# A change to a kernel

A Trainium2 kernel in Tile. Each change is traced through the code before it is run; then its result is given, and at the end why.

## The inputs

From the reference program:

~~~python
D_MODEL = 1024
BATCH = 1
SEQ = 1024
DEPTH = 1
CHUNK = 64
LEFT_CHUNKS = 8
BAND = (LEFT_CHUNKS + 1) * CHUNK
ATT_HEADS = 8
ATT_HEAD_DIM = 64
ATT_WIDTH = ATT_HEADS * ATT_HEAD_DIM
MAX_REL_DIST = 128
SGU_CHUNK = 128
SGU_GROUPS = 4
SGU_WIDTH = 512
SGU_GROUP_DIM = SGU_WIDTH // SGU_GROUPS
N_BRANCHES = 2
IN_WIDTH = 3 * ATT_WIDTH + 2 * SGU_WIDTH + N_BRANCHES * D_MODEL
D_FF = -(-(8 * D_MODEL) // (3 * 256)) * 256
EPS = 1e-6
kernel_name = "hybrid_chunk_attn_sgu_block"
_first_inputs = setup_inputs
_narrow_inputs = setup_inputs
~~~

The reference program's inputs, by name, type and shape:

~~~text
x: float32 [1, 1024, 1024]
norm_mix: float32 [1, 1024]
w_in: float32 [1, 1024, 4608]
att_rel_bias: float32 [1, 8, 257]
sgu_norm_gain: float32 [1, 512]
sgu_norm_bias: float32 [1, 512]
sgu_w: float32 [1, 4, 128, 128]
sgu_b: float32 [1, 4, 128]
w_br_att: float32 [1, 512, 1024]
w_br_sgu: float32 [1, 512, 1024]
b_gate: float32 [1, 2, 1024]
w_out: float32 [1, 1024, 1024]
norm_ffn: float32 [1, 1024]
w_ffn_in: float32 [1, 1024, 5632]
w_ffn_out: float32 [1, 2816, 1024]
norm_final: float32 [1024]
~~~

## The kernel

This version passes the check below. Parts that the changes do not touch are left out, as marked.

~~~python
from contextlib import ExitStack
from itertools import chain
import numpy as np
import concourse.bass as bass
import concourse.tile as tile
from concourse import mybir
from concourse._compat import with_exitstack
from concourse.masks import make_identity
F32 = mybir.dt.float32
F32R = mybir.dt.float32r
AF = mybir.ActivationFunctionType
OP = mybir.AluOpType
P = 128
D = 1024
S = 1024
KB = D // P
HALF = 512
NT = S // P
HEADS = 8
DH = 64
PAIRS = HEADS // 2
BANDT = 5
GROUPS = 4
DFF = 2816
FB = DFF // P
PARTS = 3
LAST = FB - 6 * PARTS
TAKE_F = (0, 2, 1, 2, 0, 2, 3, 2, 2, 4, 2, 1)
TAKE_G = (0, 2, 1, 1, 1, 3, 2, 2, 2, 2, 2, 1, 1, 1, 1, 1, 1, 2, 1, 1, 2, 0, 3)
EARLY = (0, 0, 0, 2, 2, 0, 0)
POOL_LO = (0, 2, 6)
SUMS = (0, 0, 1, 2, 2, 2, 0, 1, 3, 3, 1, 0, 1, 0, 0, 0, 0, 0, 0, 0)
LAZY = (0, 0, 1, 1, 1, 1, 1, 1, 1, 1, 1, 1, 1, 1, 1, 1, 1, 1, 1, 1)
TAKE = (2, 2, 1, 1, 1, 1, 1, 1, 1, 1, 1, 1, 1, 1, 1, 1, 1, 1, 1, 1)
LOW_G = ((0, 1, 1, 1, 0, 1, 0, 1, 1, 1, 0, 1, 0, 1, 1, 1, 0, 1, 0, 1, 1), (1, 0, 0, 0, 0, 1, 1, 0, 1, 0, 0, 1, 0, 0, 1, 0, 1, 1, 0, 0, 1))
SHARES = (((4, 5), (4, 4)), ((4, 3), (4, 4)), ((4, 3), (6, 4)), ((4, 4), (3, 3)))
WAKE = 18
SUM_AT, SPREAD_AT = 12, 8
EPS = 1e-6
NEG = -1e30
GELU_A = 0.044715
GELU_C = 0.7978845608028654
@with_exitstack
def encoder_block(ctx: ExitStack, tc: tile.TileContext, xT, w_in, w_v, w_vs, w_att, w_sgu, w_out,
                  w_ffn_in, w_ffn_out, rel, sgu_wT, sgu_rows, sgu_b, vecs, out):
    nc = tc.nc
    PSUM = bass.MemoryType.PSUM
    const = ctx.enter_context(tc.tile_pool(name="const", bufs=1))
    slots = ctx.enter_context(tc.tile_pool(name="slots", bufs=36))
    wpool = ctx.enter_context(tc.tile_pool(name="wpool", bufs=2))
    tmps = ctx.enter_context(tc.tile_pool(name="tmps", bufs=4))
    small = ctx.enter_context(tc.tile_pool(name="small", bufs=4))
    dram = ctx.enter_context(tc.tile_pool(name="dram", bufs=1, space=bass.MemoryType.DRAM))
    mixer = ctx.enter_context(ExitStack())
    more = mixer.enter_context(tc.tile_pool(name="more", bufs=4))
    ps_d = ctx.enter_context(tc.tile_pool(name="ps_d", bufs=2, space=PSUM))
    banks = ctx.enter_context(ExitStack())
    ps_w = banks.enter_context(tc.tile_pool(name="ps_w", bufs=1, space=PSUM))
    ctx.enter_context(tc.manual_schedule())
    def slot(name, shape=(P, S), dt=F32, pool=slots):
        return pool.tile(list(shape), dt, name=name, tag="slot")
    def tmp(name):
        return tmps.tile([P, HALF], F32, name=name, tag="tmp")
    halves = (slice(0, HALF), slice(HALF, S))
    psum = {"wide": ps_w, "dense": [(ps_d, "dense", 2)], "n": 0}
    def dense_ps(name):
        pools = psum["dense"]
        psum["n"] += 1
        pool, tag, bufs = pools[psum["n"] % len(pools)]
        return pool.tile([P, HALF], F32, name=name, tag=tag, bufs=bufs)
    def wide_ps(name, tag, shape=(P, S)):
        if psum["wide"] is None:
            return dense_ps(name)
        return psum["wide"].tile(list(shape), F32, name=name, tag=tag, bufs=1 + (tag == "v"))
    units = []
    def block(name, src, cols, keep=None, lo_engine=None):
        units.append(dict(name=name, src=src, cols=cols, keep=keep, lo_engine=lo_engine))
        return units[-1]
    state = {"dma": 0, "split": 0, "current": None, "due": None}
    def two_slots(name, pool=slots):
        return [slot(f"{name}_{part}", dt=F32R, pool=pool) for part in ("hi", "lo")]
    def hi_lo_slot(name):
        t = slot(name, (P, 2, HALF), F32R)
        return t[:, 0], t[:, 1]
    def weight_parts(name, pool=wpool):
        return [pool.tile([P, D], F32R, name=f"{name}_{part}", tag=part) for part in ("hi", "lo")]
    def dma_to(n):
        while state["dma"] < min(n, len(units)):
            u = units[state["dma"]]
            u["raw"] = wpool.tile([P, u["cols"]], F32, name=u["name"] + "_raw", tag="raw")
            nc.sync.dma_start(u["raw"], u["src"])
            state["dma"] += 1
# ... lines 93 to 105 left out
    def split_to(n):
        while state["split"] < min(n, len(units)):
            drain(state["current"] or split_unit(D))
    def split_some():
        if state["current"] is None and state["split"] < min(state["due"], len(units)):
            state["current"] = split_unit(HALF)
        if state["current"] is not None:
            next(state["current"], 0)
    def split_soon(n):
        if state["due"] is None:
            split_to(n)
        else:
            state["due"] = n
    def begin(u):
        n = units.index(u)
        split_to(n + 1)
        dma_to(n + 3)
        split_soon(n + 2)
    def split(dst, src, lo_engine=None):
        hi, lo = dst
        nc.scalar.copy(hi, src)
        (lo_engine or nc.gpsimd).tensor_tensor(out=lo, in0=src, in1=hi.bitcast(F32), op=OP.subtract)
    def passes(u, k, rhs):
        hi, lo = rhs
        wh, wl = u["hi"][:, k * P:(k + 1) * P], u["lo"][:, k * P:(k + 1) * P]
        return ((wh, hi), (wh, lo), (wl, hi))
    def half_unit(u, rhs, s, ps):
        kc = len(rhs)
        for k in range(kc):
            for i, (w, x) in enumerate(passes(u, k, rhs[k])):
                nc.tensor.matmul(ps, w, x[:, s], start=k == 0 and i == 0, stop=k == kc - 1 and i == 2)
                yield
    def put_low(low):
        engine, lo, src, hi = low.pop(0)
        engine.tensor_tensor(out=lo, in0=src, in1=hi, op=OP.subtract)
    def multiply(ps, weights, blocks, first):
        wh, wl = weights
        last = len(blocks) - 1
        for k, (hi, lo) in enumerate(blocks):
            ws = slice(k * P, (k + 1) * P)
            for n, (w, x) in enumerate(((wh, hi), (wh, lo), (wl, hi))):
                nc.tensor.matmul(ps, w[:, ws], x, start=first and k == 0 and n == 0, stop=k == last and n == 2,
                                 skip_group_check=True)
    pending = []
    def late_ops(keep, n=None):
        while len(pending) > keep and n != 0:
            if next(pending[0], 0) == 0:
                pending.pop(0)
            elif n is not None:
                n -= 1
    def dense(u, rhs, evac):
        begin(u)
        for half in range(2):
            ps = dense_ps(f"{u['name']}_{half}")
            s = slice(half * HALF, (half + 1) * HALF)
            late_ops(1)
            yield from half_unit(u, rhs, s, ps)
            if half:
                split_soon(units.index(u) + 3)
            ops = evac(half, s, ps)
            if ops is not None:
                pending.append(ops)
    def take(gen, n):
        for _ in range(n):
            if next(gen, 0) == 0:
                return
    def drain(*gens):
        for g in gens:
            for _ in g:
                pass
# ... lines 176 to 191 left out
    vec = const.tile([P, 40], F32, name="vec")
    nc.sync.dma_start(vec, vecs)
    g_mix, g_ffn, g_fin, b_gate = vec[:, 0:8], vec[:, 8:16], vec[:, 16:24], vec[:, 24:40]
    ident = const.tile([P, P], F32, name="ident")
    make_identity(nc, ident)
    ones = const.tile([P, 1], F32, name="ones")
    nc.gpsimd.memset(ones, 1.0)
    minus_half = const.tile([P, NT], F32, name="minus_half")
    nc.gpsimd.memset(minus_half, -0.5)
    def inverse_rms(name, ss, n):
        a = small.tile([P, n], F32, name=name + "_a", tag="rms_a")
        y = small.tile([P, n], F32, name=name + "_y", tag="rms_y")
        t = small.tile([P, n], F32, name=name + "_t", tag="rms_t")
        nc.vector.tensor_scalar(a, ss, 1.0 / D, EPS, op0=OP.mult, op1=OP.add)
        return newton(y, a, t)
    def newton(y, a, t):
        nc.gpsimd.tensor_tensor(out=y, in0=a, in1=minus_half[:, :a.shape[1]], op=OP.pow)
        nc.vector.scalar_tensor_tensor(t, y, -0.5, y, op0=OP.mult, op1=OP.mult)
        nc.vector.tensor_tensor(out=t, in0=t, in1=a, op=OP.mult)
        nc.vector.scalar_tensor_tensor(y, t, 1.5, y, op0=OP.add, op1=OP.mult)
        return y
    def sum_features(name, acc, n, tag="v"):
        ps = wide_ps(name, tag, (P, HALF if tag == "v" else S))
        for i in range(n):
            nc.tensor.matmul(ps[:, i:i + 1], acc[:, i * P:(i + 1) * P], ones, start=True, stop=True)
        return ps[:, :n]
    def spread(cols, ps, n):
        for i in range(n):
            nc.tensor.transpose(ps[:, i * P:(i + 1) * P], cols[:, i:i + 1].to_broadcast([P, P]), ident)
    xg = []
    acc = slot("acc")
    def load_x(k, parts=1):
        x.append(slot(f"x{k}"))
        xg.append((slot(f"xh{k}", dt=F32R), slot(f"xl{k}", dt=F32R)))
        for s in halves if parts == 2 else (slice(0, S),):
            nc.sync.dma_start(x[k][:, s], xT[k * P:(k + 1) * P, s])
            yield 1
            hi, lo = (part[:, s] for part in xg[k])
            nc.scalar.activation(hi, x[k][:, s], AF.Copy, scale=g_mix[:, k:k + 1])
            nc.vector.scalar_tensor_tensor(lo, x[k][:, s], g_mix[:, k:k + 1], hi.bitcast(F32),
                                           op0=OP.mult, op1=OP.subtract)
    def square_x(k):
        q = acc if k == 0 else slot(f"xq{k}")
        if k in POOL_SQUARES:
            nc.gpsimd.tensor_tensor(out=q, in0=x[k], in1=x[k], op=OP.mult)
        else:
            nc.scalar.activation(q, x[k], AF.Square)
        if k:
            nc.vector.tensor_tensor(out=acc, in0=acc, in1=q, op=OP.add)
    def load_first(c0, c1):
        s = slice(c0 * P, c1 * P)
        for u in (qw[0], kw[0]):
            if c0 == 0:
                for part in ("raw", "hi", "lo"):
                    u[part] = wpool.tile([P, D], F32 if part == "raw" else F32R, name=u["name"] + part, tag=part)
            nc.sync.dma_start(u["raw"][:, s], u["src"][:, s])
        yield 1
        for u in (qw[0], kw[0]):
            hi, lo, raw = (u[part][:, s] for part in ("hi", "lo", "raw"))
            nc.scalar.copy(hi, raw)
            nc.gpsimd.tensor_tensor(out=lo, in0=raw, in1=hi.bitcast(F32), op=OP.subtract)
    awake = wide_ps("awake", "s")[:, :P]
    warm = small.tile([P, 1], F32, name="warm", tag="warm", bufs=1)
    nc.scalar.activation(warm, ones, AF.Square)
    POOL_SQUARES = (2, 3)
# ... lines 257 to 274 left out
    for _ in range(WAKE):
# ... lines 276 to 283 left out
    def project(ps, pieces, t):
        for k in range(KB):
            u, i = pieces[k // 2], k % 2
            wh, wl = (u[part][:, i * HALF:(i + 1) * HALF] for part in ("hi", "lo"))
            hi, lo = (x[:, t * P:(t + 1) * P] for x in xg[k])
            for n, (a, b) in enumerate(((hi, wh), (hi, wl), (lo, wh))):
                nc.tensor.matmul(ps, a, b, start=k == 0 and n == 0, stop=k == KB - 1 and n == 2)
                yield
# ... lines 292 to 295 left out
    rstd_tok = const.tile([P, NT], F32, name="rstd_tok")
    def head_operands(j):
        return {n: slot(f"{n}{j}", dt=F32R) for n in ("qa", "qb", "ka", "kb", "kl")}
    def q_evac(o):
        def evac(half, s, ps):
            t = tmp("qt")
            nc.vector.scalar_tensor_tensor(t, ps, DH ** -0.5, rstd[:, s], op0=OP.mult, op1=OP.mult)
            yield 1
            nc.scalar.copy(o["qa"][:DH, s], t[:DH])
            yield 1
            nc.scalar.copy(o["qb"][DH:, s], t[DH:])
            yield 1
            nc.gpsimd.tensor_tensor(out=o["qa"][DH:, s], in0=t[:DH], in1=o["qa"][:DH, s].bitcast(F32), op=OP.subtract)
            nc.gpsimd.tensor_tensor(out=o["qb"][:DH, s], in0=t[DH:], in1=o["qb"][DH:, s].bitcast(F32), op=OP.subtract)
        return evac
# ... lines 311 to 355 left out
    def load_bias(h):
        b = apool.tile([P, band], F32, name=f"bias{h}", tag="bias", bufs=3)
        nc.sync.dma_start(b[:, 3 * P:], rel[h])
        biases[h] = b
    def fill_bias(h):
        b = biases[h]
        nc.scalar.copy(b[:, :3 * P], b[:, 3 * P:3 * P + 1].to_broadcast([P, 3 * P]))
        nc.gpsimd.memset(b[DH:, :64], NEG)
        nc.gpsimd.memset(b[:DH, band - 64:], NEG)
    steps = [(2 * j + n, (t + 4 * n) % NT) for j in range(PAIRS) for t in range(NT) for n in range(2)]
    live = {}
    def scores(i):
# ... lines 368 to 373 left out
        parts = 2 if nb == BANDT else 1
# ... lines 375 to 381 left out
        p = apool.tile([P, band], F32, name=f"p{i}", tag="p")
        low, tot, inv = (small.tile([P, 1], F32, name=f"{n}{i}", tag=n) for n in ("low", "tot", "inv"))
# ... lines 384 to 389 left out
    def exponents(i):
        e = live[i]
        nc.scalar.activation(e["p"], e["p"], AF.Exp, bias=e["low"], scale=-1.0, accum_out=e["tot"])
        nc.vector.reciprocal(e["inv"], e["tot"])
        nc.vector.tensor_scalar(e["p"], e["p"], e["inv"], None, op0=OP.mult)
    pairs = {}
    def turn(i):
# ... lines 397 to 402 left out
        if t % 2 == 0:
            pairs[h] = apool.tile([P, 2, band], F32R, name=f"pth{i}", tag="pth")
        hi = pairs[h][:, t % 2]
        lo = apool.tile([P, band], F32R, name=f"ptl{i}", tag="ptl")
# ... lines 407 to 413 left out
        hi, lo = e["pt"]
# ... lines 415 to 443 left out
    def put_values(i):
        h, t = steps[i]
        if t % 2 == 0:
            return
        ps = outs.pop(h)
        r = slice((h % 2) * DH, (h % 2) * DH + DH)
        dst = att[h // 2][r, (t - 1) * P:(t + 1) * P]
        low = apool.tile([P, 2 * P], F32, name=f"low{i}", tag="low", bufs=1)[:DH]
        nc.scalar.copy(low, ps[DH:])
        nc.vector.tensor_tensor(out=dst, in0=ps[:DH], in1=low, op=OP.add)
    def project_pair(j):
        qk[j] = head_operands(j)
        yield from dense(qw[j], xg, q_evac(qk[j]))
        yield from dense(kw[j], xg, k_evac(qk[j]))
    def gelu_ops(x):
        a = tmp("gelu")
        def cubic():
            nc.scalar.activation(a, x, AF.Square)
            yield 1
            nc.vector.tensor_scalar(a, a, GELU_A, 1.0, op0=OP.mult, op1=OP.add)
            yield 1
            nc.gpsimd.tensor_tensor(out=a, in0=a, in1=x, op=OP.mult)
            yield 1
            yield 1
        def rest(dst):
            nc.scalar.activation(a, a, AF.Tanh, scale=GELU_C)
            yield 1
            nc.vector.scalar_tensor_tensor(dst, a, 1.0, x, op0=OP.add, op1=OP.mult)
            yield 1
        return cubic, rest
    gu = []
    def project_u(g):
        def evac(half, s, ps):
            if half == 0:
                gu.append(slot(f"gu{g}", pool=more if g < 2 else slots))
            x = tmp("ux")
            nc.vector.tensor_tensor(out=x, in0=ps, in1=rstd[:, s], op=OP.mult)
            yield 1
            cubic, rest = gelu_ops(x)
            yield from cubic()
            yield from rest(gu[g][:, s])
        yield from dense(uw[g], xg, evac)
    early = {}
    def early_gate(b):
        def evac(half, s, ps):
            if half == 0:
                early[b] = slot(f"early{b}", pool=more if b else slots)
            nc.vector.tensor_tensor(out=early[b][:, s], in0=ps, in1=rstd[:, s], op=OP.mult)
            if b:
                gate_of_first(b, s)
        return evac
    def gate_of_first(b, s):
        gate = early[b][:, s]
        nc.scalar.activation(gate, gate, AF.Sigmoid, bias=b_gate[:, KB * b:KB * b + 1])
    with tc.tile_pool(name="apool", bufs=2) as apool:
# ... lines 499 to 542 left out
    late = mixer.enter_context(tc.tile_pool(name="late", bufs=6))
    psum.update(dense=[(ps_d, "dense", 2)] * 2 + [(ps_w, "v", 2)] * 2, n=-1)
    vh = []
    rows = slot("rows", (P, 2, HALF))
# ... lines 547 to 550 left out
    def gate_values():
# ... lines 552 to 556 left out
        agg = small.tile([P, NT, 2], F32, name="agg", tag="agg", bufs=1)
        scale = small.tile([P, NT], F32, name="lnr", tag="lnr", bufs=1)
        rest = {}
        def gelu_end(t):
            y = vh[t // 2][:, t % 2]
            drain(rest.pop(t)(y))
            stats = small.tile([P, 6], F32, name=f"stats{t}", tag="stats")
            nc.vector.bn_stats(stats, y)
            nc.vector.bn_aggr(agg[:, t], stats)
        def deviations(t0, n):
            a, s = (small.tile([P, n], F32, name=f"ln{x}{t0}", tag=f"ln{x}") for x in "as")
            r = scale[:, t0:t0 + n]
            nc.vector.tensor_scalar(a, agg[:, t0:t0 + n, 1], 0.25, EPS, op0=OP.mult, op1=OP.add)
            newton(r, a, s)
            nc.vector.tensor_scalar(r, r, 0.5, None, op0=OP.mult)
        def normalize(t):
            y = vh[t // 2][:, t % 2]
            nc.vector.scalar_tensor_tensor(y, y, agg[:, t, 0:1], rows[:, 0], op0=OP.subtract, op1=OP.mult)
            nc.vector.scalar_tensor_tensor(y, y, scale[:, t:t + 1], rows[:, 1], op0=OP.mult, op1=OP.add)
# ... lines 576 to 602 left out
    def mix_positions(g):
        pair = sgu[g] = two_slots(f"sgu{g}")
        mp = wide_ps(f"mix{g}", "st"[g % 2], (P, NT, P))
        for t in range(NT):
            nc.tensor.matmul(mp[:, t], vh[t // 2][:, t % 2, g * P:(g + 1) * P], mix[:, 0, g], start=True, stop=True)
        for half in range(2):
            s = slice(half * HALF, (half + 1) * HALF)
            m = tmp("mixed")
            nc.vector.tensor_tensor(out=m.rearrange("p (n t) -> p n t", n=4), in0=mp[:, 4 * half:4 * half + 4],
                                    in1=mix[:, 1, g][:, None, :].to_broadcast([P, 4, P]), op=OP.add)
            nc.vector.scalar_tensor_tensor(m, m, 0.5, gu[g][:, s], op0=OP.mult, op1=OP.mult)
            split([d[:, s] for d in pair], m)
    branch = {(b, half): [] for b in range(2) for half in range(2)}
    def of_branch(b, half, j):
        return branch[b, half][j // 2][:, j % 2]
    first_half = [None] * KB
    def split_merged(js):
        for j in js:
            if first_half[j - j % 2] is None:
                tiles = [slot(f"merged{part}{j}", (P, 2, HALF), F32R) for part in ("hi", "lo")]
                for n in range(2):
                    first_half[j - j % 2 + n] = [t[:, n] for t in tiles]
            nc.scalar.copy(first_half[j][0], of_branch(0, 0, j))
        yield 1
        for j in js:
            hi, lo = first_half[j]
            nc.vector.tensor_tensor(out=lo, in0=of_branch(0, 0, j), in1=hi.bitcast(F32), op=OP.subtract)
    def branch_evac(b, j):
        def evac(half, s, ps):
            if j % 2 == 0:
                branch[b, half].append(slot(f"br{b}_{half}_{j}", (P, 2, HALF)))
            dst = of_branch(b, half, j)
            if j:
                nc.scalar.copy(dst, ps)
            else:
                nc.vector.tensor_tensor(out=dst, in0=ps, in1=early[b][:, s], op=OP.mult)
                if b:
                    sum_ = of_branch(0, half, 0)
                    nc.gpsimd.tensor_tensor(out=sum_, in0=sum_, in1=dst, op=OP.add)
        return evac
    right_m, xn, low_m = {}, [], []
    def at(k, half):
        return xn[k][half] if k == KB - 1 else xn[k][:, halves[half]]
    def put_m(name, k, src, tiles, n, engine=nc.vector):
        hi, lo = (t[:, n] for t in tiles)
        right_m.setdefault(name, []).append((hi, lo))
        nc.scalar.copy(hi, src)
        low_m.append((engine, lo, src, hi.bitcast(F32)))
        if len(low_m) > 1:
            put_low(low_m)
    def minus(dst, a, b):
        nc.vector.tensor_tensor(out=dst, in0=a, in1=b, op=OP.subtract)
    def gate_operands():
        raw, tiles = [], None
# ... lines 657 to 659 left out
        def norm(k, s):
            last = k == KB - 1
            dst = tmp("xn7")[:, :] if last and s == halves[1] else raw[k][:, s]
            nc.vector.scalar_tensor_tensor(dst, raw[k][:, s], g_mix[:, k:k + 1], rstd[:, s], op0=OP.mult, op1=OP.mult)
            return dst
# ... lines 665 to 721 left out
        for n, _ in enumerate(dense(bw[0, j], attT, branch_evac(0, j))):
# ... lines 723 to 732 left out
    ps_f = ctx.enter_context(tc.tile_pool(name="ps_f", bufs=6, space=PSUM))
# ... lines 734 to 741 left out
    def load_gate(b, j, half=None):
        if j < KB:
            src = w_in[12 + KB * b + j]
            if b:
                raws_m[b, j, half] = places[:, half]
                nc.sync.dma_start(raws_m[b, j, half], src[:, halves[half]])
            else:
                t = wpool.tile([P, D], F32, name=f"wg{b}_{j}", tag="raw")
                nc.sync.dma_start(t, src)
                raws_m[b, j, 0], raws_m[b, j, 1] = (t[:, s] for s in halves)
    def prepare_m(n):
        while state_m["next"] < min(n, len(order_m)):
# ... lines 754 to 757 left out
            a11, a12, a21, a22 = (raws_m.get((b, j, half)) for b in range(2) for half in range(2))
            def combine(dst, op, x, y):
                nc.vector.tensor_tensor(out=dst, in0=x, in1=y, op=op)
                return dst
            if p == "6":
                live_m[j]["s3"] = combine(late.tile([P, HALF], F32, name=f"s3_{j}", tag="s3", bufs=1), OP.subtract, a11, a21)
# ... lines 764 to 776 left out
    def product_m(i):
        p, j = order_m[i]
        e = live_m[j]
        name, first = (f"p{p}", True) if p in "12" else bank_of[p]
        if first:
            e[name] = dense_ps(f"m{name}_{j}")
        multiply(e[name], [x[:, i % 2 * HALF:(i % 2 + 1) * HALF] for x in parts_m[i // 2]], right_m[moving[p]], first)
    def collect_m(i):
        p, j = order_m[i]
        e = live_m[j]
        def gate(b, x, src):
            nc.scalar.activation(x, src, AF.Sigmoid, bias=b_gate[:, KB * b + j:KB * b + j + 1])
        def op(engine, out, x, y, op):
            engine.tensor_tensor(out=out, in0=x, in1=y, op=op)
        vector, pool = nc.vector, nc.gpsimd if j < KB - 1 else nc.vector
        def whole():
            js = {2: (0, 1), 3: (2, 3), 5: (4, 5), 6: (6,), 7: (7,)}.get(j, ())
            if js:
                yield 1
                yield from split_merged(js)
                for n in js:
                    yield 1
                    dst = of_branch(0, int(n > 3), n % 4)
                    pool.tensor_tensor(out=dst, in0=of_branch(0, 1, n), in1=dst, op=OP.subtract)
        if p == "1":
            e["s"] = of_branch(1, j - 1, 0) if j < 3 else late.tile([P, HALF], F32, name=f"p1_{j}", tag="p1", bufs=1)
# ... lines 803 to 842 left out
        for n, _ in enumerate(dense(bw[1, j], sgu, branch_evac(1, j))):
# ... lines 844 to 855 left out
    def load_w(j):
        pool = wpool if j in (0, 2) else fpool if j in (4, 6) else None
        raws_w[j] = slot(f"wo{j}") if pool is None else pool.tile([P, D], F32, name=f"wo{j}", tag="raw")
        nc.sync.dma_start(raws_w[j], w_out[j])
    def combine_w(r):
        (a11, a12), (a21, a22) = ([raws_w[2 * r + row][:, s] for s in halves] for row in range(2))
        kept_w[r] = slot(f"wo_s{r}", (P, 2, HALF))
        s1, s4 = (kept_w[r][:, n] for n in range(2))
        minus_w[r] = combine(f"wo_s3_{r}", OP.subtract, a11, a21)
        yield 1
        nc.vector.tensor_tensor(out=s1, in0=a21, in1=a22, op=OP.add)
        yield 1
        minus(a11, s1, a11)
        yield 1
        minus(s4, a12, a11)
        yield 1
# ... lines 872 to 887 left out
    def operands_w():
        low, tiles = [], {}
        def put_w(name, k, src):
            if k % 2 == 0:
                tiles[name] = [slot(f"{name}w{x}{k}", (P, 2, HALF), F32R) for x in "hl"]
            hi, lo = (t[:, k % 2] for t in tiles[name])
            right_w.setdefault(name, []).append((hi, lo))
            nc.scalar.copy(hi, src)
            low.append((nc.gpsimd if k == 2 and name != "t2" else nc.vector, lo, src, hi.bitcast(F32)))
            if len(low) > 1:
                put_low(low)
        def m(half, k):
            return of_branch(0, half, k)
        for k in range(4):
            t2 = late.tile([P, HALF], F32, name=f"t2_{k}", tag="s3", bufs=1) if k == 0 else tmp(f"t2_{k}")
# ... lines 903 to 913 left out
    for i, (p, j) in enumerate(order_m):
# ... lines 915 to 923 left out
        for g in pending[:]:
            if next(g, 0) == 0:
                pending.remove(g)
        g = collect_m(i)
        if next(g, 0):
            pending.append(g)
        take(ending, (4, 3, 3, 3, 2, 2)[i] if i < 6 else 0)
    while pending:
        for g in pending[:]:
            if next(g, 0) == 0:
                pending.remove(g)
    mixer.close()
    ffn = ctx.enter_context(ExitStack())
    fpool = ffn.enter_context(tc.tile_pool(name="fpool", bufs=2))
    def ftmp(name):
        return fpool.tile([P, HALF], F32, name=name, tag="ftmp", bufs=6)
    h = []
    h_dram = dram.tile([KB, P, S], F32, name="h_dram")
    act_dram = dram.tile([FB, P, S], F32, name="act_dram")
    def add_squares(acc, x, first, engine):
        if first:
            nc.scalar.activation(acc, x, AF.Square)
            return
        q = tmp("sq")[:, :x.shape[1]]
        nc.scalar.activation(q, x, AF.Square)
        engine.tensor_tensor(out=acc, in0=acc, in1=q, op=OP.add)
    def residual(j):
        if j < KB:
            h.append(slot(f"h{j}"))
            nc.sync.dma_start(h[j], xT[j * P:(j + 1) * P, :])
    def operand(name):
        return [[slot(f"{name}{part}{i}", (P, 2, HALF), F32R) for i in range(2)] for part in "hl"]
    def put(name, k, src, lo_engine):
        split([x[k // 2][:, k % 2] for x in right[name]], src, lo_engine)
    right = {}
    exact = [slot(f"exact{i}", (P, 2, HALF)) for i in range(KB // 2)]
    def normed(k, s, bc, dst):
        nc.vector.scalar_tensor_tensor(dst, h[k][:, s], g_ffn[:, k:k + 1], bc, op0=OP.mult, op1=OP.mult)
    AHEAD = 4
    order = [("1", 0)] + [x for f in range(1, AHEAD) for x in (("1", f), ("2", f - 1))] + [("2", AHEAD - 1)]
    for f in range(FB):
        order += [("5", f)] * (f == 0 or f >= AHEAD) + [("6", f), ("3", f), ("7", f)]
        if f + 1 < AHEAD:
            order += [("5", f + 1), ("4", f)]
        elif f + 1 < FB:
            order += [("1", f + 1), ("4", f), ("2", f + 1)]
        else:
            order += [("4", f)]
    raws, sums, parts, state_f = {}, {}, {}, {"next": 0}
    def load_raw(f, i):
        name = f"f{'gu'[i]}{f}"
        pool = (fpool, wpool)[i if f < 2 else 1 - f % 2]
        t = slot(name) if 2 <= f < AHEAD else pool.tile([P, D], F32, name=name, tag="raw")
        nc.sync.dma_start(t, w_ffn_in[i * FB + f])
        raws.setdefault(f, []).append(t)
    def load_pair(f):
        if f < FB:
            load_raw(f, 0)
            load_raw(f, 1)
    def combine(name, op, x, y):
        t = fpool.tile([P, HALF], F32, name=name, tag="sum", bufs=3)
        nc.vector.tensor_tensor(out=t, in0=x, in1=y, op=op)
        return t
    def prepare_to(n):
        while state_f["next"] < min(n, len(order)):
            i = state_f["next"]
            p, f = order[i]
            if i % 2 == 0:
                parts[i // 2] = weight_parts(f"w{i}", (fpool, fpool, wpool, wpool)[i // 2 % 4])
            (g0, g1), (u0, u1) = ((x[:, :HALF], x[:, HALF:]) for x in (raws[f][0], raws[f][-1]))
            if p == "5":
                src = sums["s1"] = combine(f"s1_{f}", OP.add, u0, u1)
            elif p == "6":
                src = sums["s2"] = combine(f"s2_{f}", OP.subtract, sums["s1"], g0)
            elif p == "3":
                src = combine(f"s4_{f}", OP.subtract, g1, sums["s2"])
            elif p == "7":
                src = combine(f"s3_{f}", OP.subtract, g0, u0)
            else:
                src = {"1": g0, "2": g1, "4": u1}[p]
            c = slice(i % 2 * HALF, (i % 2 + 1) * HALF)
            split([x[:, c] for x in parts[i // 2]], src)
            if (p, f) == ("7", 1):
                load_pair(5)
            if p == "4" and (f == 1 or f > 3):
                load_pair(4 if f == 1 else f + 2)
            state_f["next"] += 1
    acc = [ftmp("acc0"), ftmp("acc1")]
    right_w.update(b11=first_half[:4], b21=first_half[4:])
    lazy = []
    def finish_row(j, half, first=False, last=False):
# ... lines 1015 to 1017 left out
        else:
            q = tmp("sq")
            nc.scalar.activation(q, x, AF.Square)
            if last:
                do_lazy(99)
            lazy.append(lambda: (nc.vector if last else nc.gpsimd).tensor_tensor(out=acc[half], in0=acc[half], in1=q, op=OP.add))
            if last:
                do_lazy(99)
        if half:
            nc.sync.dma_start(h_dram[j], h[j])
    def do_lazy(n):
        for _ in range(min(n, len(lazy))):
            lazy.pop(0)()
    def add_to(j, half, x, engine=nc.vector):
        dst = h[j][:, halves[half]]
        engine.tensor_tensor(out=dst, in0=dst, in1=x, op=OP.add)
    def collect_w(i):
# ... lines 1035 to 1037 left out
        if p == "1":
            x = ftmp(f"p1w{r}")
            nc.scalar.copy(x, ps)
            for row, half in ((1, 0), (0, 1), (1, 1)):
                lazy.append(lambda j=2 * r + row, half=half: add_to(j, half, x, nc.gpsimd))
        elif p == "2":
            add_to(2 * r, 0, ps)
            finish_row(2 * r, 0, r == 0)
        elif p == "6":
            add_to(2 * r, 1, ps)
        elif p == "7":
            add_to(2 * r + 1, 1, ps)
        elif p == "4":
            add_to(2 * r + 1, 0, ps)
            finish_row(2 * r + 1, 0, last=r == 3)
        elif p == "5":
            add_to(2 * r + 1, 1, ps)
            finish_row(2 * r + 1, 1, r == 0)
# ... lines 1056 to 1064 left out
    def first_operands(k):
        if k % 4 == 0:
            right[("b11", "b21")[k // 4]] = operand(("b11", "b21")[k // 4])
        blk = exact[k // 2][:, k % 2]
        normed(k, halves[0], bc, blk)
        put(("b11", "b21")[k // 4], k % 4, blk, nc.gpsimd if k in POOL_LO else nc.vector)
    AHEAD_W = [3] * 14 + [5] * 14
    combining = chain(*(combine_w(r) for r in range(4)))
    STAGE = order_w.index(("5", 0))
    for i, (p, r) in enumerate(order_w):
# ... lines 1075 to 1083 left out
        if n == 3:
            for f in range(AHEAD):
                load_raw(f, 0)
        if n == 6:
# ... lines 1088 to 1095 left out
        if n == 1:
            ps2 = dense_ps("bc2_0")
            spread(cols, ps2, 4)
            bc = ftmp("bc")
            nc.scalar.copy(bc, ps2)
        collect_w(i)
        take(combining, SUMS[i] if i < 20 else 0)
        do_lazy(LAZY[i] if i < 20 else 1)
        take(others_w, TAKE[i] if i < 20 else 9)
        for k in ((), (0,), (1,), (2,), (3,), (4,), (5,), (6, 7))[n] if n >= 0 else ():
            first_operands(k)
    live = {}
    def product(i):
        p, f = order[i]
        e = live.setdefault(f, {})
        name, first = bank_of[p]
        if first:
            e[name] = dense_ps(f"{name}_{f}")
        multiply(e[name], [x[:, i % 2 * HALF:(i % 2 + 1) * HALF] for x in parts[i // 2]],
                 [[x[k // 2][:, k % 2] for x in right[moving[p]]] for k in range(4)], first)
        if i % 2:
            del parts[i // 2]
    def store_act(f, half, x):
        nc.sync.dma_start(act_dram[f][:, halves[half]], x)
    def collect(i):
        p, f = order[i]
        e = live[f]
        if p == "1":
            if f < 2:
                e["sg"] = [ftmp(f"p1_{f}"), ftmp(f"g0_{f}")]
            else:
                t = slot(f"sg{f}", (P, 2, HALF))
                e["sg"] = [t[:, 0], t[:, 1]]
            nc.scalar.copy(e["sg"][0], e["c1"])
        elif p == "2":
            nc.scalar.activation(e["sg"][1], e["c1"], AF.Silu)
        elif p == "5":
            e["p15"] = ftmp(f"p15_{f}")
            nc.scalar.copy(e["p15"], e["c3"])
            nc.gpsimd.tensor_tensor(out=e["p15"], in0=e["p15"], in1=e["sg"][0], op=OP.add)
        elif p == "6":
            e["g"] = tmp(f"g{f}")
            nc.vector.tensor_tensor(out=e["g"], in0=e["c2"], in1=e["sg"][0], op=OP.add)
        elif p == "3":
            nc.vector.tensor_tensor(out=e["g"], in0=e["c3"], in1=e["g"], op=OP.add)
            nc.scalar.activation(e["g"], e["g"], AF.Silu)
        elif p == "7":
            u = tmp(f"u1_{f}")
            nc.vector.tensor_tensor(out=u, in0=e["c2"], in1=e["p15"], op=OP.add)
            nc.vector.tensor_tensor(out=u, in0=u, in1=e["g"], op=OP.mult)
            store_act(f, 1, u)
        else:
            u = tmp(f"u0_{f}")
            nc.vector.tensor_tensor(out=u, in0=e["c2"], in1=e["sg"][0], op=OP.add)
            nc.vector.tensor_tensor(out=u, in0=u, in1=e["sg"][1], op=OP.mult)
            store_act(f, 0, u)
            del live[f]
    b12, t12, b22 = [], [], []
    def at(tiles, k):
        return tiles[k // 2][:, k % 2]
    def fill(tiles, name):
        tiles.extend(slot(f"{name}{i}", (P, 2, HALF)) for i in range(2))
    def other_operands(bc):
        low = []
        def put_later(name, k, src):
            hi, lo = (x[k // 2][:, k % 2] for x in right[name])
            nc.scalar.copy(hi, src)
            low.append((nc.vector if k % 2 else nc.gpsimd, lo, src, hi.bitcast(F32)))
            if len(low) > 1:
                put_low(low)
        fill(b12, "b12")
        fill(t12, "t12")
        right["t1"] = operand("t1")
        for k in range(4):
            normed(k, halves[1], bc, at(b12, k))
            nc.vector.tensor_tensor(out=at(t12, k), in0=at(b12, k), in1=at(exact, k), op=OP.subtract)
            put_later("t1", k, at(t12, k))
            yield 1
        fill(b22, "b22f")
        right["t2"] = operand("t2")
        for k in range(4):
            normed(4 + k, halves[1], bc, at(b22, k))
            nc.vector.tensor_tensor(out=at(t12, k), in0=at(b22, k), in1=at(t12, k), op=OP.subtract)
            put_later("t2", k, at(t12, k))
            yield 1
        right["b22"] = operand("b22")
        for k in range(4):
            put_later("b22", k, at(b22, k))
            yield 1
        for name, tiles, x, y in (("t3", b12, b22, b12), ("t4", exact[2:], exact[2:], t12)):
            right[name] = operand(name)
            for k in range(4):
                nc.vector.tensor_tensor(out=at(tiles, k), in0=at(x, k), in1=at(y, k), op=OP.subtract)
                put_later(name, k, at(tiles, k))
                yield 1
        put_low(low)
    others = iter(())
    last_pair = order.index(("4", FB - 2))
    for i in range(last_pair - 5):
        prepare_to(i + 4)
        product(i)
        collect(i)
        if i == 0:
            load_raw(2, 1)
            load_raw(3, 1)
            cols = inverse_rms("rms2_1", sum_features("ss2_1", acc[1], 4), 4)
        if i == 1:
            bc = dense_ps("bc2_1")
            spread(cols, bc, 4)
            others = other_operands(bc)
        take(others, TAKE_F[i] if i < len(TAKE_F) else 2)
    order_g = [(0, r, p) for p, r in (("1", 0), ("1", 1), ("1", 2), ("2", 0), ("1", 3), ("2", 1), ("2", 2), ("2", 3))]
    order_g += [(c, r, p) for c in range(PARTS) for r in range(4) for p in ("1652734" if c else "65734")]
    fo = [block(f"fo{j}", w_ffn_out[j][:, PARTS * 6 * P:], LAST * P, keep=hi_lo_slot,
                lo_engine=nc.vector if j == 1 else None) for j in range(KB)]
    staged, right_g, act = {}, {}, {}
    W3 = 3 * P
    def stage_act(f):
        staged[f] = slot(f"stage{f}")
        nc.sync.dma_start(staged[f], act_dram[f])
    def operands_g(c):
        low = []
        one, two = ([staged.pop(6 * c + 3 * i + k) for k in range(3)] for i in range(2))
        x = {n: [t[:, halves[h]] for t in ts] for n, ts, h in
             (("b11", one, 0), ("b12", one, 1), ("b21", two, 0), ("b22", two, 1))}
        x.update(t1=x["b11"], t2=x["b11"], t3=x["b12"], t4=x["b21"])
        sums = dict(t1=("b12", "b11"), t2=("b22", "t1"), t3=("b22", "b12"), t4=("b21", "t2"))
        n = 0
        for name in ("b11", "t1", "t2", "b21", "t3", "b22", "t4") if c else ("b11", "b21", "t1", "t2", "t3", "b22", "t4"):
            right_g[c, name] = []
            for k in range(3):
                src = x[name][k]
                if name in sums:
                    y, z = (x[m][k] for m in sums[name])
                    nc.vector.tensor_tensor(out=src, in0=y, in1=z, op=OP.subtract)
                hi, lo = hi_lo_slot(f"{name}_{c}_{k}")
                right_g[c, name].append((hi, lo))
                nc.scalar.copy(hi, src)
                low.append((nc.vector if LOW_G[min(c, 1)][n] else nc.gpsimd, lo, src, hi.bitcast(F32)))
                n += 1
                if len(low) > 1:
                    put_low(low)
                yield 1
        put_low(low)
    rows_g, parts_g, sums_g, state_g = {}, {}, {}, {"next": 0}
    def load_rows(n):
        c, r = n // 4, n % 4
        if c < PARTS:
            rows_g[c, r] = []
            for j in (2 * r, 2 * r + 1):
                t = slot(f"fo{c}_{j}") if r % 2 or n == 2 else wpool.tile([P, D], F32, name=f"fo{c}_{j}", tag="raw")
                nc.sync.dma_start(t[:, :2 * W3], w_ffn_out[j][:, c * 2 * W3:(c + 1) * 2 * W3])
                rows_g[c, r].append(t)
    def prepare_g(n):
        while state_g["next"] < min(n, len(order_g)):
            i = state_g["next"]
            c, r, p = order_g[i]
            s_g = sums_g.setdefault(r, {})
            (a11, a12), (a21, a22) = ((t[:, :W3], t[:, W3:2 * W3]) for t in rows_g[c, r])
            def combine(name, op, x, y):
                t = tmp(f"{name}_{i}")[:, :W3]
                nc.vector.tensor_tensor(out=t, in0=x, in1=y, op=op)
                return t
            if p == "6":
                s_g["s1"] = combine("s1", OP.add, a21, a22)
                src = s_g["s2"] = combine("s2", OP.subtract, s_g["s1"], a11)
            elif p == "3":
                src = combine("s4", OP.subtract, a12, s_g["s2"])
            elif p == "7":
                src = combine("s3", OP.subtract, a11, a21)
            else:
                src = {"1": a11, "2": a12, "4": a22, "5": s_g.get("s1")}[p]
            t = wpool.tile([P, D], F32R, name=f"g{i}", tag=("hi", "lo")[i % 2])
            parts_g[i] = t[:, :W3], t[:, HALF:HALF + W3]
            split(parts_g[i], src)
            if p == "4":
                load_rows(4 * c + r + 2 if c else {0: 4, 3: 5}.get(r, 4 * PARTS))
            state_g["next"] += 1
    banks_g = {}
    def product_g(i):
        c, r, p = order_g[i]
        name, first = bank_of[p]
        if first:
            banks_g[name, r] = dense_ps(f"{name}_{c}_{r}")
        multiply(banks_g[name, r], parts_g.pop(i), right_g[c, moving[p]], first)
    def collect_g(i):
        c, r, p = order_g[i]
        if p == "1" and c == 0:
            nc.scalar.copy(first_g[:, r], banks_g["c1", r])
            return
        name, row, half = {"1": ("c1", None, None), "2": ("c1", 0, 0), "5": ("c3", 1, 1), "3": ("c3", 0, 1),
                           "6": ("c2", 0, 1), "7": ("c2", 1, 1), "4": ("c2", 1, 0)}[p]
        dst = first_g[:, r] if p == "1" else h[2 * r + row][:, halves[half]]
        nc.vector.tensor_tensor(out=dst, in0=dst, in1=banks_g[name, r], op=OP.add)
        if p == "4" and c == PARTS - 1:
            for row, half in ((0, 1), (1, 1), (1, 0)):
                dst = h[2 * r + row][:, halves[half]]
                nc.gpsimd.tensor_tensor(out=dst, in0=dst, in1=first_g[:, r], op=OP.add)
    def split_act(f):
        act[f] = two_slots(f"act{f}")
        split(act[f], staged.pop(f), nc.vector)
    coming = iter(())
    for i in range(last_pair - 5, len(order)):
        f = i - last_pair + 5
        if f < 6:
            stage_act(f)
        if order[i] == ("5", FB - 1):
            coming = operands_g(0)
            load_rows(0)
            load_rows(1)
            load_rows(2)
        prepare_to(i + 5)
        product(i)
        collect(i)
        take(coming, 2 if order[i] in (("5", FB - 1), ("6", FB - 1), ("3", FB - 1)) else 1)
        if order[i] == ("6", FB - 1):
            prepare_g(1)
            load_rows(3)
        if order[i] == ("7", FB - 1):
            prepare_g(3)
            product_g(0)
    prepare_g(4)
    ffn.close()
    gpool = ctx.enter_context(tc.tile_pool(name="gpool", bufs=1))
    h_all = gpool.tile([P, KB, S], F32, name="h_all", tag="h")
    h = [h_all[:, j] for j in range(KB)]
    first_g = gpool.tile([P, 4, HALF], F32, name="first_g", tag="first")
    for j in range(0, KB, 2):
        nc.sync.dma_start(h_all[:, j:j + 2], h_dram[j:j + 2].rearrange("k p t -> p k t"))
    later = [i for i in range(8) if order_g[i][2] == "2"]
    for i, (c, r, p) in enumerate(order_g):
        n = i - 28 * c
        prepare_g(i + 4)
        if i:
            product_g(i)
        if i not in later:
            collect_g(i)
        if n == i and 12 <= i < 16:
            collect_g(later[i - 12])
        f = n - (5 if c else 8)
        if 0 <= f < 6 and 6 * (c + 1) + f < FB:
            stage_act(6 * (c + 1) + f)
        if c + 1 < PARTS:
            if n == (12 if c else 14):
                coming = operands_g(c + 1)
        elif n in (12, 15, 18, 21):
            split_act(6 * PARTS + (n - 12) // 3)
        take(coming, TAKE_G[i] if i < len(TAKE_G) else 1)
        if i == len(order_g) - 4:
            split_to(units.index(fo[0]) + 1)
    act = [act[f] for f in range(6 * PARTS, FB)]
    acc = slot("acc3")
    begin(fo[0])
    token_parts = ((0, 512), (512, 768), (768, 1024))
    squares = {}
    def finish(i):
# ... lines 1352 to 1362 left out
        spread(cols, ps, n)
        rstd = tmp(f"rstd3_{i}")[:, :b - a]
        nc.scalar.copy(rstd, ps)
        yield 1
        for j in range(KB):
            pool = j % 3 == 2
            (nc.gpsimd if pool else nc.vector).tensor_tensor(
                out=h[j][:, s], in0=h[j][:, s], in1=rstd if pool else ps, op=OP.mult)
            if j in (0, 2, 5, 7):
                j0 = {0: 0, 2: 1, 5: 3, 7: 6}[j]
                rows = out[j0 * P:(j + 1) * P, s]
                nc.sync.dma_start(rows.rearrange("(k p) t -> p k t", p=P), h_all[:, j0:j + 1, s])
            yield 1
    end = iter(())
# ... lines 1377 to 1394 left out
def _blocks(w):
    k, n = w.shape[0] // P, w.shape[1] // P
    return np.ascontiguousarray(w.reshape(k, P, n, P).transpose(2, 1, 0, 3).reshape(n, P, k * P))
def _pieces(w):
    return np.ascontiguousarray(w.reshape(4, 2, P, HALF).transpose(0, 2, 1, 3).reshape(4, P, 2 * HALF))
def kernel(**inputs):
# ... lines 1401 to 1424 left out
    aps = {n[3:]: nc.dram_tensor(n, v.shape, mybir.dt.from_np(v.dtype), kind="ExternalInput").ap()
           for n, v in arrays.items()}
    out = nc.dram_tensor("out", (D, S), F32, kind="ExternalOutput").ap()
# ... lines 1428 to 1432 left out
~~~

## The check

Each version is built for the chip and then run in the instruction-level simulator with its race detector on. The run must end, and the outputs must be finite and agree with the reference within bounds. A version can fail by a data race, a semaphore race, a deadlock, NaN or inf, wrong values, a read of memory that it has not written, or a refusal by the build. The simulator fills memory that was never written with NaN and refuses most reads of bytes that still belong to an earlier tile. Tile gives a tile its slot at its first write; tiles of one tag take their slots in the order in which the code first writes them, while other ready work may be reordered; a deadlock over slots is found when the kernel is built.

## Change 1, to the kernel above

~~~diff
--- before.py
+++ after.py
@@ -29,6 +29,8 @@
 TAKE_G = (0, 2, 1, 1, 1, 3, 2, 2, 2, 2, 2, 1, 1, 1, 1, 1, 1, 2, 1, 1, 2, 0, 3)
 EARLY = (0, 0, 0, 2, 2, 0, 0)
 POOL_LO = (0, 2, 6)
+VECTOR_LO = "1247"
+MAKE_FROM = 18
 SUMS = (0, 0, 1, 2, 2, 2, 0, 1, 3, 3, 1, 0, 1, 0, 0, 0, 0, 0, 0, 0)
 LAZY = (0, 0, 1, 1, 1, 1, 1, 1, 1, 1, 1, 1, 1, 1, 1, 1, 1, 1, 1, 1)
 TAKE = (2, 2, 1, 1, 1, 1, 1, 1, 1, 1, 1, 1, 1, 1, 1, 1, 1, 1, 1, 1)
@@ -969,7 +971,7 @@
             order += [("1", f + 1), ("4", f), ("2", f + 1)]
         else:
             order += [("4", f)]
-    raws, sums, parts, state_f = {}, {}, {}, {"next": 0}
+    raws, sums, parts, state_f, low_f = {}, {}, {}, {"next": 0}, []
     def load_raw(f, i):
         name = f"f{'gu'[i]}{f}"
         pool = (fpool, wpool)[i if f < 2 else 1 - f % 2]
@@ -1002,7 +1004,14 @@
             else:
                 src = {"1": g0, "2": g1, "4": u1}[p]
             c = slice(i % 2 * HALF, (i % 2 + 1) * HALF)
-            split([x[:, c] for x in parts[i // 2]], src)
+            hi, lo = (x[:, c] for x in parts[i // 2])
+            nc.scalar.copy(hi, src)
+            while low_f:
+                put_low(low_f)
+            if f >= AHEAD and p in VECTOR_LO:
+                low_f.append((nc.vector, lo, src, hi.bitcast(F32)))
+            else:
+                nc.gpsimd.tensor_tensor(out=lo, in0=src, in1=hi.bitcast(F32), op=OP.subtract)
             if (p, f) == ("7", 1):
                 load_pair(5)
             if p == "4" and (f == 1 or f > 3):
@@ -1131,8 +1140,7 @@
             nc.scalar.activation(e["sg"][1], e["c1"], AF.Silu)
         elif p == "5":
             e["p15"] = ftmp(f"p15_{f}")
-            nc.scalar.copy(e["p15"], e["c3"])
-            nc.gpsimd.tensor_tensor(out=e["p15"], in0=e["p15"], in1=e["sg"][0], op=OP.add)
+            nc.vector.tensor_tensor(out=e["p15"], in0=e["c3"], in1=e["sg"][0], op=OP.add)
         elif p == "6":
             e["g"] = tmp(f"g{f}")
             nc.vector.tensor_tensor(out=e["g"], in0=e["c2"], in1=e["sg"][0], op=OP.add)
@@ -1189,7 +1197,47 @@
                 put_later(name, k, at(tiles, k))
                 yield 1
         put_low(low)
+    order_g = [(0, r, p) for p, r in (("1", 0), ("1", 1), ("1", 2), ("2", 0), ("1", 3), ("2", 1), ("2", 2), ("2", 3))]
+    order_g += [(c, r, p) for c in range(PARTS) for r in range(4) for p in ("1652734" if c else "65734")]
+    W3 = 3 * P
+    g_dram = dram.tile([len(order_g), P, 2 * W3], F32, name="g_dram")
+    def weights_g():
+        late_lo = []
+        def finish_lo():
+            for n, t, src in late_lo:
+                nc.vector.tensor_tensor(out=t[:, W3:2 * W3], in0=src, in1=t[:, :W3].bitcast(F32), op=OP.subtract)
+                nc.sync.dma_start(g_dram[n], t[:, :2 * W3].bitcast(F32))
+            late_lo.clear()
+        for c in range(PARTS):
+            for r in range(4):
+                rows = [slot(f"fo{c}_{j}") for j in (2 * r, 2 * r + 1)]
+                for t, j in zip(rows, (2 * r, 2 * r + 1)):
+                    nc.sync.dma_start(t[:, :2 * W3], w_ffn_out[j][:, c * 2 * W3:(c + 1) * 2 * W3])
+                yield 1
+                yield 1
+                (a11, a12), (a21, a22) = ((t[:, :W3], t[:, W3:2 * W3]) for t in rows)
+                kept = slot(f"gs{c}_{r}", (P, 2, HALF))
+                s1, s3 = (kept[:, n, :W3] for n in range(2))
+                for p in "1725634":
+                    if p == "7":
+                        nc.vector.tensor_tensor(out=s3, in0=a11, in1=a21, op=OP.subtract)
+                    elif p == "5":
+                        nc.vector.tensor_tensor(out=s1, in0=a21, in1=a22, op=OP.add)
+                    elif p == "6":
+                        nc.vector.tensor_tensor(out=a11, in0=s1, in1=a11, op=OP.subtract)
+                    elif p == "3":
+                        nc.vector.tensor_tensor(out=a12, in0=a12, in1=a11, op=OP.subtract)
+                    src = {"1": a11, "2": a12, "4": a22, "5": s1, "6": a11, "7": s3, "3": a12}[p]
+                    n = order_g.index((c, r, p))
+                    t = slot(f"g{n}", dt=F32R)
+                    nc.scalar.copy(t[:, :W3], src)
+                    finish_lo()
+                    late_lo.append((n, t, src))
+                    yield 1
+                finish_lo()
+                yield 1
     others = iter(())
+    making = weights_g()
     last_pair = order.index(("4", FB - 2))
     for i in range(last_pair - 5):
         prepare_to(i + 4)
@@ -1204,12 +1252,12 @@
             spread(cols, bc, 4)
             others = other_operands(bc)
         take(others, TAKE_F[i] if i < len(TAKE_F) else 2)
-    order_g = [(0, r, p) for p, r in (("1", 0), ("1", 1), ("1", 2), ("2", 0), ("1", 3), ("2", 1), ("2", 2), ("2", 3))]
-    order_g += [(c, r, p) for c in range(PARTS) for r in range(4) for p in ("1652734" if c else "65734")]
+        if i >= MAKE_FROM:
+            take(making, 1)
+    drain(making)
     fo = [block(f"fo{j}", w_ffn_out[j][:, PARTS * 6 * P:], LAST * P, keep=hi_lo_slot,
                 lo_engine=nc.vector if j == 1 else None) for j in range(KB)]
     staged, right_g, act = {}, {}, {}
-    W3 = 3 * P
     def stage_act(f):
         staged[f] = slot(f"stage{f}")
         nc.sync.dma_start(staged[f], act_dram[f])
@@ -1237,39 +1285,13 @@
                     put_low(low)
                 yield 1
         put_low(low)
-    rows_g, parts_g, sums_g, state_g = {}, {}, {}, {"next": 0}
-    def load_rows(n):
-        c, r = n // 4, n % 4
-        if c < PARTS:
-            rows_g[c, r] = []
-            for j in (2 * r, 2 * r + 1):
-                t = slot(f"fo{c}_{j}") if r % 2 or n == 2 else wpool.tile([P, D], F32, name=f"fo{c}_{j}", tag="raw")
-                nc.sync.dma_start(t[:, :2 * W3], w_ffn_out[j][:, c * 2 * W3:(c + 1) * 2 * W3])
-                rows_g[c, r].append(t)
+    parts_g, state_g = {}, {"next": 0}
     def prepare_g(n):
         while state_g["next"] < min(n, len(order_g)):
             i = state_g["next"]
-            c, r, p = order_g[i]
-            s_g = sums_g.setdefault(r, {})
-            (a11, a12), (a21, a22) = ((t[:, :W3], t[:, W3:2 * W3]) for t in rows_g[c, r])
-            def combine(name, op, x, y):
-                t = tmp(f"{name}_{i}")[:, :W3]
-                nc.vector.tensor_tensor(out=t, in0=x, in1=y, op=op)
-                return t
-            if p == "6":
-                s_g["s1"] = combine("s1", OP.add, a21, a22)
-                src = s_g["s2"] = combine("s2", OP.subtract, s_g["s1"], a11)
-            elif p == "3":
-                src = combine("s4", OP.subtract, a12, s_g["s2"])
-            elif p == "7":
-                src = combine("s3", OP.subtract, a11, a21)
-            else:
-                src = {"1": a11, "2": a12, "4": a22, "5": s_g.get("s1")}[p]
-            t = wpool.tile([P, D], F32R, name=f"g{i}", tag=("hi", "lo")[i % 2])
-            parts_g[i] = t[:, :W3], t[:, HALF:HALF + W3]
-            split(parts_g[i], src)
-            if p == "4":
-                load_rows(4 * c + r + 2 if c else {0: 4, 3: 5}.get(r, 4 * PARTS))
+            t = wpool.tile([P, D], F32R, name=f"g{i}", tag=("raw", "hi", "lo")[i % 3])
+            nc.sync.dma_start(t[:, :2 * W3].bitcast(F32), g_dram[i])
+            parts_g[i] = t[:, :W3], t[:, W3:2 * W3]
             state_g["next"] += 1
     banks_g = {}
     def product_g(i):
@@ -1301,16 +1323,12 @@
             stage_act(f)
         if order[i] == ("5", FB - 1):
             coming = operands_g(0)
-            load_rows(0)
-            load_rows(1)
-            load_rows(2)
         prepare_to(i + 5)
         product(i)
         collect(i)
         take(coming, 2 if order[i] in (("5", FB - 1), ("6", FB - 1), ("3", FB - 1)) else 1)
         if order[i] == ("6", FB - 1):
             prepare_g(1)
-            load_rows(3)
         if order[i] == ("7", FB - 1):
             prepare_g(3)
             product_g(0)
@@ -1325,7 +1343,7 @@
     later = [i for i in range(8) if order_g[i][2] == "2"]
     for i, (c, r, p) in enumerate(order_g):
         n = i - 28 * c
-        prepare_g(i + 4)
+        prepare_g(i + 6)
         if i:
             product_g(i)
         if i not in later:
~~~

### Trace

1. The diff, hunk by hunk.
   - Constants `VECTOR_LO = "1247"` and `MAKE_FROM = 18` are added.
   - A list `low_f` is added.
   - `prepare_to` writes `hi` on ScalarE, empties `low_f`, then either defers the low part to VectorE or issues it on GpSimd.
   - `collect` "5": one VectorE add reads bank `c3` and `e["sg"][0]` and writes `ftmp` `p15`.
   - `order_g` and `W3` move up. `g_dram` [84, 128, 768] and `weights_g` are new, with tiles of tag `slot`.
   - The first FFN loop takes `making` from i = 18, then `drain(making)`.
   - `prepare_g` loads finished parts from `g_dram` into `wpool` tags raw/hi/lo by i % 3.
   - The `load_rows` calls go.
   - The last loop calls `prepare_g(i + 6)`.

2. Length of `order`. The head has 8 entries. f = 0 adds 6 (indices 8 to 13), f = 1 adds 5 (14 to 18), f = 2 adds 5 (19 to 23), f = 3 adds 6 (24 to 29). f = 4 to 20 add 7 each, 119 in all, and f = 21 adds `5, 6, 3, 7, 4`. The sum is 154, so the last index is 153, `("4", 21)`. `last_pair` is `("4", 20)` at index 147, and the first loop runs i = 0 to 141.

3. The deferred low parts: is each written before `multiply` reads it? The first with f >= AHEAD is `("1", 4)` at index 27. `prepare_to(i + 4)` prepares it at i = 24, and index 28 follows at i = 25 with `while low_f: put_low(low_f)`. `product(27)` is at i = 27, so the write is traced first and Tile orders the matmul behind it.
   In the middle, index 100 is prepared at i = 97 and flushed at i = 98, ahead of `product(100)`. That closes for every entry that has a successor.

4. The source of a deferred low part: can it be overwritten? For `("4", f)`, `load_pair(f + 2)` is traced before the deferred read of u1. The new raw tiles are other tiles of the same tag, whose first write waits for the old tile's release, and that release includes the later read. The low op needs only `hi` and the old raw tile, so it does not wait on the new DMA. For "7", `s3` is a `sum` tile with 3 buffers, read one entry later; it likewise needs nothing newer. No overwrite follows.

5. The last entries. From i = 142 the loop calls `prepare_to(i + 5)`. At i = 149 this is 154, so index 153 is prepared there.
   - Index 152 `("7", 21)` was appended at i = 148. Index 153 copies its `hi`, then flushes 152's low part.
   - Index 153 has f = 21 >= 4 and p = "4", which is in `"1247"`, so it runs `low_f.append((nc.vector, lo, src, hi.bitcast(F32)))`.
   - Then `state_f["next"]` is 154, and later calls find `min(n, len(order))` = 154 and do nothing.
   Who empties the list now? `low_f` is a new name. The diff holds it only at its definition, in the `while`, and in the append. `put_low(low_f)` is called nowhere outside the loop body of `prepare_to`; `operands_g` and `other_operands` flush their own `low`. The subtraction for index 153 is never issued.

6. Who reads those bytes? `product(153)` at i = 153 calls `multiply` with `x[:, i % 2 * HALF:(i % 2 + 1) * HALF]` of `parts[76]`, which is columns 512 to 1023. The third pass, `(wl, hi)`, uses that half of the `lo` tile as stationary operand for all four k.
   `parts[76]` comes from `weight_parts` with `i // 2 % 4` = 0, so from `fpool`, tag lo, bufs 2. Its first half is written by 152's low op, which gives the tile its slot. The second half still holds what an earlier `lo` tile of this tag left there. The new tile never writes it, so the bytes still belong to an earlier tile. This read does not depend on the schedule.

7. Change to "5": operand legality. VectorE reads one PSUM input, `c3`, and one SBUF input, `sg[0]`, and writes fp32 SBUF. The Trainium skill's PSUM page allows at most one PSUM tensor input per VectorE instruction, and this has one. `sg[0]` was filled by `collect` of "1", earlier. "3" accumulates into `c3` afterwards, and Tile orders that matmul behind the read.

8. Slot space for `weights_g`, against 36.
   - Seven operands of 4 slots make 28. `TAKE_F` sums to 21, so `others` ends at i = 11 and its temporaries are free.
   - At i = 21: `sg2` and `sg3` 2, `fg3` and `fu3` 2, rows 2, `kept` 1, `g` tiles for "1" and "7" 2. The total is 37.
   Does this lock? The hi copy for "7" may have to wait. The tile for "1" is released by its VectorE subtraction and its DMA, which need only its own `hi` and the rows. They are traced after the blocked copy but do not depend on it, and they are on other queues than ScalarE's: VectorE's and SP's.
   In steady state (f >= 4) the count is 28 + 2 + 5 = 35. A build deadlock is not shown by the lines, though how `manual_schedule` treats the blocked copy stays a small doubt.

9. Arithmetic of `weights_g`, order "1725634". "7" forms a11 − a21 before "6" overwrites a11 with s1 − a11. "2" copies a12 before "3" overwrites it. When "6" writes a11, the late low part of "1" has been issued at the next entry. The low part of "2" is flushed at "5", before a12 changes. For "6", its low part is flushed after the copy of "3", with a11 unchanged. For c = 0 all seven names occur among the 8 head entries plus `65734`, so `order_g.index` finds each.

10. `g_dram` and reload. The writes `g_dram[n]` and the reads `g_dram[i]` are accesses of one Tile DRAM tile. The Trainium skill's DMA page says two DMAs on one queue are not ordered and the completion semaphore must be waited for; Tile supplies that wait for the read after write. `drain(making)` traces every write before the first `prepare_g(1)`.

11. Buffers of `prepare_g(i + 6)`: three tags times 2 buffers hold 6 tiles. At i = 6, tile 11 takes the slot of tile 5, whose product is already traced. At i = 0, tiles 0 to 5 fill all six. The reads stop at column 768 and the DMA writes 768 columns. `split_unit`, which touches `fo` near the end, is left out and not guessed at.

12. Weighing. The missing low part for index 153 is certain on every schedule, with the reader `product(153)` in plain sight. The slot pressure at i = 21 would come earlier, at the build, but independent ready work relieves it. The other changed places close. The forecast is that the kernel builds and the simulator refuses the matmul's read of the unwritten half of the last `lo` weight tile.

Verdict before the run: it reads memory that it has not written, or goes out of bounds (chance of passing: 4 in 100).

### Result

The version read memory that it had not written, or went out of bounds.

~~~text
RuntimeError: Attempt to read data for sbuf tensor w152_lo_9744 (id: 1507) accessed memory that's potentially conflicting with
  - w144_lo_9594 (line 88, id: 1483)
~~~

## Trying a fix

Step 5 found this fault. `w152_lo_9744` is the lo tile of `parts[76]`; the unissued low part of index 153 leaves its right half to `w144_lo_9594`, the `parts[72]` tile two `fpool` tiles earlier. A repair must flush `low_f` when the last entry is prepared.

~~~diff
--- before.py
+++ after.py
@@ -1011,4 +1011,6 @@
             if f >= AHEAD and p in VECTOR_LO:
                 low_f.append((nc.vector, lo, src, hi.bitcast(F32)))
+                if i == len(order) - 1:
+                    put_low(low_f)
             else:
                 nc.gpsimd.tensor_tensor(out=lo, in0=src, in1=hi.bitcast(F32), op=OP.subtract)
~~~

Index 153 is prepared at i = 149, so its low part is now traced four products before `product(153)` reads it, and Tile orders the two. The list then ends empty. The patch adds no tile and one VectorE operation whose inputs are ready. The build already succeeded, so a slot deadlock is unlikely. What remains is a fault after this read, in the reload from `g_dram` or the left-out `fo` splitting; both look sound. Chance of passing: 90 in 100.

The patched version passed the check.

The run confirms the cure: index 153's low part is written on VectorE before `product(153)`, with nothing of the change undone except that this one entry is no longer deferred. The patched version was not run on a chip. "A repair must flush `low_f` when the last entry is prepared" is too narrow: a flush at any point after the append and before `product(153)`, or issuing the subtraction at once, would write the bytes. The lists of `other_operands`, `operands_g` and `weights_g` are emptied after their last entry in printed lines; no final flush of `low_m` or of the list in `operands_w` is printed, and both have left-out lines after them.

## Why change 1 failed

The rule that decides the case comes from the check: most reads of bytes that still belong to an earlier tile are refused, and this matmul's read of its stationary operand is one of them. Before the change, `split` issued both parts of an entry at once, so no entry depended on a successor.

On a chip the matmul would add a product with the stale low part of index 145, `("7", 20)`: wrong arithmetic. Its size against the bounds is not run.

The trace in hindsight. Steps 5 and 6 decided it and hold. Recounted, `order` has 8 + 6 + 5 + 5 + 6 + 119 + 5 = 154 entries and index 153 is prepared at i = 149. One example in step 3 is false: index 100 is `("5", 14)`, and "5" is not in `VECTOR_LO`, so its low part is not deferred and flushed at i = 98 but issued at once on GpSimd at i = 97. The step's conclusion for entries that have a successor still holds. Step 6 left the earlier tile unnamed. Step 7's bank order leans on `bank_of`, which is not printed. Step 8's doubt about 37 slots wanted at i = 21 is settled: this version built, and the patched version keeps the same demand. No second fault was claimed, and none showed.

To carry over. When a change defers an operation to a list that only the next loop trip empties, run the last trip by hand: check that its condition cannot append, or that a flush follows before the first reader of those bytes.
